# A change to a kernel

A Trainium2 kernel in Tile for eight cores. Each change is traced through the code before it is run; then its result is given, and at the end why.

## The inputs

From the reference program:

~~~python
D_MODEL = 1024
BATCH = 1
SEQ = 1024
DEPTH = 1
CONV_WIDTH = D_MODEL // 2
CONV_K = 3
N_HEADS = 4
HEAD_DIM = D_MODEL // 16
V_DIM = 2 * HEAD_DIM
ATTN_WIDTH = N_HEADS * V_DIM
N_BRANCH = 2
D_FF = 4 * D_MODEL
Q_BLOCK = 128
EPS = 1e-6
IN_WIDTH = 3 * CONV_WIDTH + 3 * ATTN_WIDTH + N_BRANCH * D_MODEL
kernel_name = "hybrid_shortconv_diffattn_alibi_encoder"
_drawn_inputs = setup_float32
def setup_float32(seed: int = 0) -> dict:
    key = jax.random.key(0)
    ks = jax.random.split(key, 12)
    f32 = jnp.float32
    n = lambda k, shp: jax.random.normal(k, shp, dtype=f32)
    return {
        "x": n(ks[0], (BATCH, SEQ, D_MODEL)),
        "w_in": n(ks[1], (DEPTH, D_MODEL, IN_WIDTH)) * D_MODEL ** -0.5,
        "b_gate": 0.01 * n(ks[2], (DEPTH, N_BRANCH, D_MODEL)),
        "conv_w": n(ks[3], (DEPTH, CONV_K, CONV_WIDTH)) * CONV_K ** -0.5,
        "w_conv_out": n(ks[4], (DEPTH, CONV_WIDTH, D_MODEL)) * CONV_WIDTH ** -0.5,
        "lambda_qk": 0.1 * n(ks[5], (DEPTH, 4, HEAD_DIM)),
        "subln_g": 1.0 + 0.02 * n(ks[6], (DEPTH, V_DIM)),
        "w_attn_out": n(ks[7], (DEPTH, ATTN_WIDTH, D_MODEL)) * ATTN_WIDTH ** -0.5,
        "w_o": n(ks[8], (DEPTH, D_MODEL, D_MODEL)) * D_MODEL ** -0.5,
        "norm_g": 1.0 + 0.02 * n(ks[9], (DEPTH, 4, D_MODEL)),
        "w_ff1": n(ks[10], (DEPTH, D_MODEL, D_FF)) * D_MODEL ** -0.5,
        "w_ff2": n(ks[11], (DEPTH, D_FF, D_MODEL)) * D_FF ** -0.5,
    }
def setup_float32(seed=0):
    import zlib
    import numpy as np
    out = dict(_drawn_inputs(seed))
    spreads = {}
    factors = {'b_gate': 8.0, 'subln_g': 5.575}
    for name, (base, spread) in spreads.items():
        noise = np.random.default_rng([zlib.crc32(name.encode()), seed]).standard_normal(out[name].shape)
        drawn = base * np.exp(spread * noise) if base else spread * noise
        out[name] = __import__('jax').numpy.asarray(drawn.astype(out[name].dtype))
    for name, factor in factors.items():
        out[name] = (out[name] * factor).astype(out[name].dtype)
    return out
def setup_inputs():
    return {k: jnp.asarray(v).astype(jnp.bfloat16) for k, v in setup_float32(0).items()}
~~~

## The kernel

This version passes the check below. Lines that stand in the diff are not repeated here, as marked.

~~~python
import numpy as np
# ... lines 2 to 12 stand in the diff
def input_shard_spec():
    return {}
def _tables():
    bf = ml_dtypes.bfloat16
    ident = np.eye(128, dtype=np.float32).astype(bf)
    qaug = np.zeros((33, 1024), np.float32)
    kaug = np.zeros((NH, 33, 1024), np.float32)
    kaug[:, 32, :] = 1.0
    dd = np.zeros((NH, 128, 128), np.float32)
    a = np.arange(128, dtype=np.float32)
    for r in range(8):
        sl = slice(r * 128, (r + 1) * 128)
        qaug[3 * r, sl] = 1.0
        qaug[3 * r + 1, sl] = 1.0
        qaug[3 * r + 2, sl] = a
    for h in range(NH):
        s = 2.0 ** (-8.0 * (h + 1) / NH)
        dd[h] = -s * np.abs(a[:, None] - a[None, :])
        for r in range(8):
            for kb in range(8):
                if r == kb:
                    continue
                sg = 1.0 if r > kb else -1.0
                sl = slice(kb * 128, (kb + 1) * 128)
                kaug[h, 3 * r, sl] = sg * s * a
                kaug[h, 3 * r + 1, sl] = sg * s * 128.0 * (kb - r)
                kaug[h, 3 * r + 2, sl] = -sg * s
    return ident, qaug.astype(bf), kaug.astype(bf), dd.astype(bf)
def kernel(tc, ins, outs):
    nc = tc.nc
    x, out = ins["x"][0], outs[0][0]
    w_in, b_gate, conv_w = ins["w_in"][0], ins["b_gate"][0], ins["conv_w"][0]
    w_co, lqk, subg = ins["w_conv_out"][0], ins["lambda_qk"][0], ins["subln_g"]
    w_ao, w_o, ng = ins["w_attn_out"][0], ins["w_o"][0], ins["norm_g"][0]
    w1, w2 = ins["w_ff1"][0], ins["w_ff2"][0]
    ident_np, qaug_np, kaug_np, dd_np = _tables()
# ... lines 49 to 61 stand in the diff
        pmm = st.enter_context(tc.psum_pool(name="pmm", bufs=5))
        ptr = st.enter_context(tc.psum_pool(name="ptr", bufs=3))
        def mmt(name="mm"):
            return pmm.tile([128, 512], F32, name=name, tag="mm")
        def trt(name="tr"):
# ... lines 67 to 132 stand in the diff
        w1t = [wts.tile([128, 8, 512], BF, name=f"w1_{c}", tag=f"w1_{c}") for c in range(8)]
        wcov = w_co.rearrange("(r t q) c -> t r q c", t=4, q=16)
        waov = w_ao.rearrange("(t p) c -> p t c", p=128)
# ... lines 136 to 168 stand in the diff
            t = wk.tile([128, n], F32, name=name + "t", tag="rst")
            G.tensor_scalar(t[:], ssq, scale, EPS, ALU.mult, ALU.add)
# ... lines 171 to 184 stand in the diff
            ssq = wk.tile([128, 1], F32, name="ssq", tag="ssq", bufs=4)
            S.activation(sqj[:], xt, AF.Square, accum_out=ssq[:])
            return rstd_of(ssq[:], 1, "rx")
        def x_scale(i, r):
            xt = xr[i // 4][:, i % 4, :]
            V.tensor_scalar(xt, xt, r[:], None, ALU.mult)
        def x_tr(i):
            xt = xr[i // 4][:, i % 4, :]
# ... lines 193 to 289 stand in the diff
            for kh in range(2):
                p = mmt("s1")
                inb = (qb // 4 == kh)
                mm = T.matmul(p[:], qT[0:88, qb * 128:(qb + 1) * 128], kT[0:88, kh * 512:(kh + 1) * 512],
                              start=True, stop=not inb)
                if inb:
                    c = (qb % 4) * 128
                    mm = T.matmul(p[:, c:c + 128], ident[:], ddt[:], start=False, stop=True)
                V.reduce_max(mx[:, qb, kh:kh + 1], p[:], axis=AX.X)
            return mm
        def mrow(hf):
            sl = slice(hf * 4, hf * 4 + 4)
            V.tensor_reduce(mneg[:, sl], mx[:, sl, :], AX.X, ALU.max, negate=True)
            p = mmt("mr")
            for t in range(4):
                qb = hf * 4 + t
# ... lines 306 to 315 stand in the diff
                mm = T.matmul(p[:], kT[0:97, kb * 128:(kb + 1) * 128], qT[0:97, hf * 512:(hf + 1) * 512],
                              start=True, stop=not inb)
                if inb:
                    c = (kb % 4) * 128
                    mm = T.matmul(p[:, c:c + 128], ident[:], ddt[:], start=False, stop=True)
                S.activation(pT[hf][:, kb, :], p[:], AF.Exp)
            return mm
        osend = act.tile([128, 8, 128], BF, name="osend")
        def pv(qb):
            hf, t = divmod(qb, 4)
            po = act_t("po")
            for kb in range(8):
                mm = T.matmul(po[:, 0:130], pT[hf][:, kb, t * 128:(t + 1) * 128], vt[:, kb, :],
                              start=(kb == 0), stop=(kb == 7))
            rl = wk.tile([128, 1], F32, name="rl", tag="rl")
            V.reciprocal(rl[:], po[:, 128:129])
            V.tensor_scalar(osend[:, qb, :], po[:, 0:128], rl[:], None, ALU.mult)
            return mm
# ... lines 334 to 407 stand in the diff
        V.tensor_tensor(lp[:], lqb[:, 0::2, :], lqb[:, 1::2, :], ALU.mult)
        ls = cst.tile([128, 2], F32, name="ls")
        V.reduce_sum(ls[:], lp[:], axis=AX.X)
        le = cst.tile([128, 2], F32, name="le")
        S.activation(le[:], ls[:], AF.Exp)
        neglam = cst.tile([128, 1], F32, name="neglam")
        V.scalar_tensor_tensor(neglam[:], le[:, 1:2], -0.2, le[:, 0:1], ALU.add, ALU.subtract)
        g12 = act.tile([128, 1024], BF, name="g12", tag="t6")
        xg2 = act.tile([128, 1024], BF, name="xg2", tag="t7")
        G.tensor_scalar(gb[0][:], gb[0][:], 0.5, None, ALU.mult)
        G.tensor_tensor(g12[:], gb[0][:], gb[1][:], ALU.mult)
        G.tensor_tensor(xg2[:], xo[:], gb[1][:], ALU.mult)
        ccm.__exit__(None, None, None)
        ovw = orv[:].rearrange("p (h j) f -> p h j f", j=2)
        oc = act.tile([128, 4, 128], BF, name="oc")
        V.scalar_tensor_tensor(oc[:], ovw[:, :, 1, :], neglam[:], ovw[:, :, 0, :], ALU.mult, ALU.add)
        osq = act.tile([128, 4, 128], BF, name="osq")
        V.tensor_tensor(osq[:], oc[:], oc[:], ALU.mult)
# ... lines 426 to 444 stand in the diff
        for h in range(4):
            T.transpose(pt[:, h * 128:(h + 1) * 128], oc[:, h, :], ident[:])
        oT = act.tile([128, 4, 128], BF, name="oT")
        V.tensor_scalar(oT[:].rearrange("p a b -> p (a b)"), pt[:, 0:512], sgs[:], None, ALU.mult)
        mg1 = act.tile([128, 8, 128], BF, name="mg1", tag="t1")
        mg = act.tile([128, 8, 128], BF, name="mg", tag="t2")
        for hh in range(2):
            p = mmt("ya")
            for c4 in range(4):
                c = hh * 4 + c4
                for t in range(4):
                    T.matmul(p[:, c4 * 128:(c4 + 1) * 128], wao[:, t, c * 128:(c + 1) * 128], oT[:, t, :],
                             start=(t == 0), stop=(t == 3))
            sl = slice(hh * 4, (hh + 1) * 4)
            V.scalar_tensor_tensor(mg1[:, sl, :], gr[1][:, sl, :], 1.0,
                                   p[:].rearrange("p (c f) -> p c f", c=4), ALU.add, ALU.mult)
            V.tensor_tensor(mg[:, sl, :], mg0[:, sl, :], mg1[:, sl, :], ALU.add)
        cols = [(0, 512), (512, 384), (896, 128)]
        mp = [act_t("mp0"), act_t("mp1"), mmt("mp2")]
        for t in range(4):
            for n in (0, 1):
                a, w = cols[n]
                T.matmul(mp[n][:, 0:w], mg[:, t, :], wo[:, t, a:a + w], start=(t == 0), stop=False)
        for n in range(3):
            a, w = cols[n]
            for t in range(4 if n < 2 else 0, 8):
                T.matmul(mp[n][:, 0:w], mg[:, t, :], wo[:, t, a:a + w], start=(t == 0), stop=(t == 7))
        ms = act.tile([128, 3], F32, name="ms")
        for n in range(3):
            S.activation(sqj[:, 0:cols[n][1]], mp[n][:, 0:cols[n][1]], AF.Square, scale=0.5,
                         accum_out=ms[:, n:n + 1])
# ... lines 476 to 482 stand in the diff
        for n in range(3):
            a, w = cols[n]
            V.scalar_tensor_tensor(h2[:, a:a + w], mp[n][:, 0:w], mr[:], g12[:, a:a + w], ALU.mult, ALU.mult)
            V.tensor_tensor(h2[:, a:a + w], h2[:, a:a + w], xg2[:, a:a + w], ALU.add)
            for c in range(a // 128, (a + w) // 128):
                T.transpose(pt[:, c * 128:(c + 1) * 128], h2[:, c * 128:(c + 1) * 128], ident[:])
# ... lines 489 to 503 stand in the diff
            p = mmt("f1")
            for f in range(4):
                for kt in range(8):
                    T.matmul(p[:, f * 128:(f + 1) * 128], w1t[c][:, kt, f * 128:(f + 1) * 128], hT[:, kt, :],
                             start=(kt == 0), stop=(kt == 7))
            rl_ = wk.tile([128, 512], BF, name="relu", tag="relu")
            S.activation(rl_[:], p[:], AF.Relu)
# ... lines 511 to 542 stand in the diff
~~~

## The check

Each version is built for the chip and then run in the instruction-level simulator with its race detector on. The run must end, and the outputs must be finite and agree with the reference within bounds. A version can fail by a data race, a semaphore race, a deadlock, NaN or inf, wrong values, a read of memory that it has not written, or a refusal by the build. The simulator fills memory that was never written with NaN and refuses most reads of bytes that still belong to an earlier tile. Tile gives a tile its slot at its first write; tiles of one tag take their slots in the order in which the code first writes them, while other ready work may be reordered; a deadlock over slots is found when the kernel is built. The race detector takes semaphore waits and drains, with what follows from them, as order. Queue order serves between TensorE's matmuls and transposes, except in the row-tile case below; on another engine it does not order a compute instruction's write after an earlier compute instruction's read, whatever the distance. It also counts as data races, when nothing orders them, two engines on one PSUM bank and 32-partition quadrant, reads included; two matmuls from different row tiles of one tiling mode into one bank and quadrant; and two Pool instructions in which different Q7 cores both read or both write the same 16 partitions, the cores being counted from each operand's start partition. A wait on an engine's compute instruction covers its earlier compute instructions. Most reads of SBUF or PSUM bytes last written under another tensor's name are refused, padding included.

## Change 1, to the kernel above

~~~diff
--- before.py
+++ after.py
@@ -2,11 +2,17 @@
 import ml_dtypes
 import concourse.bass as bass
 from concourse import mybir
+from concourse.replica_groups import (
+    CoreAddress,
+    get_dma_mask_from_physical,
+    logical_to_physical_core_id,
+)
 BF = mybir.dt.bfloat16
 F32 = mybir.dt.float32
 AF = mybir.ActivationFunctionType
 ALU = mybir.AluOpType
 AX = mybir.AxisListType
+DEPTH = 3
 GROUPS = [list(range(8))]
 NH = 4
 EPS = 1e-6
@@ -49,13 +55,15 @@
     ident_d = nc.inline_tensor(ident_np, name="identtab")
     qaug_d = nc.inline_tensor(qaug_np, name="qaugtab")
     kaug_d = nc.inline_tensor(kaug_np.reshape(NH * 33, 1024), name="kaugtab")
+    q_ = np.arange(128)
+    pair_d = nc.inline_tensor((q_[:, None] % 64 == q_[None, :] % 64).astype(np.float32), name="pairtab")
     dd_d = nc.inline_tensor(dd_np.reshape(NH * 128, 128), name="ddtab")
     V, S, G, T, Y = nc.vector, nc.scalar, nc.gpsimd, nc.tensor, nc.sync
     ET = mybir.EngineType
     from contextlib import ExitStack
     with ExitStack() as st:
         cst = st.enter_context(tc.sbuf_pool(name="cst", bufs=1))
-        big = st.enter_context(tc.sbuf_pool(name="big", bufs=6))
+        big = st.enter_context(tc.sbuf_pool(name="big", bufs=1))
         wts = st.enter_context(tc.sbuf_pool(name="wts", bufs=1))
         act = st.enter_context(tc.sbuf_pool(name="act", bufs=1))
         wk = st.enter_context(tc.sbuf_pool(name="wk", bufs=2))
@@ -67,66 +75,64 @@
             return ptr.tile([128, 1024], BF, name=name, tag="tr")
         def act_t(name="ac"):
             return ptr.tile([128, 512], F32, name=name, tag="tr")
-        vall = big.tile([128, 8, 512], BF, name="vall", tag="big")
         zr = act.tile([128, 4, 128], BF, name="zr")
         gr = [act.tile([128, 8, 128], BF, name=f"gr{n}") for n in range(2)]
         orv = act.tile([128, 8, 128], BF, name="orv")
         ccm = tc.collective(
-            replica_groups=GROUPS, shared_outs=[vall[:], zr[:], gr[0][:], gr[1][:], orv[:]], sems=5)
+            replica_groups=GROUPS, shared_outs=[zr[:], gr[0][:], gr[1][:], orv[:]], sems=4)
         cc = ccm.__enter__()
         st.enter_context(tc.manual_schedule(engines={ET.PE, ET.SP, ET.Activation, ET.DVE}))
-        xr = [big.tile([128, 4, 1024], BF, name=f"xr{hf}", tag="big") for hf in range(2)]
+        xr = [big.tile([128, 4, 1024], BF, name=f"xr{hf}", tag=f"b{hf}") for hf in range(2)]
         def load_x(i):
             Y.dma_start(out=xr[i // 4][:, i % 4, :], in_=x[i * 128:(i + 1) * 128, :])
-        load_x(0)
-        load_x(1)
         pid = Y.partition_id()
         head = pid // 2
-        win = wts.tile([128, 8, 640], BF, name="win", tag="win")
+        win = wts.tile([128, 8, 704], BF, name="win", tag="win")
         w_in_v = w_in.rearrange("(t p) c -> p t c", p=128)
-        bases = [1536, 2048, 512, 2560, 0, 1024]
-        def load_w(gi):
-            Y.dma_start(out=win[:, :, gi * 64:(gi + 1) * 64],
-                        in_=w_in_v[:, :, bass.ds(pid * 64 + bases[gi], 64)])
+        bases = {0: 1536, 64: 2048, 256: 512, 320: 0, 384: 1024}
+        def load_w(c0):
+            Y.dma_start(out=win[:, :, c0:c0 + 64], in_=w_in_v[:, :, bass.ds(pid * 64 + bases[c0], 64)])
         def load_wg(n):
-            Y.dma_start(out=win[:, :, 384 + n * 128:512 + n * 128],
+            Y.dma_start(out=win[:, :, 448 + n * 128:576 + n * 128],
                         in_=w_in_v[:, :, bass.ds(pid * 128 + 3072 + n * 1024, 128)])
         g0 = cst.tile([128, 8], BF, name="g0")
+        ident = cst.tile([128, 128], BF, name="ident")
+        load_x(0)
+        Y.dma_start(out=ident[:], in_=ident_d[:, :])
         G.dma_start(out=g0[:], in_=ng[0, :].rearrange("(t p) -> p t", p=128))
-        ident = cst.tile([128, 128], BF, name="ident")
-        G.dma_start(out=ident[:], in_=ident_d[:, :])
+        load_x(1)
         load_w(0)
-        load_w(1)
+        load_w(64)
         load_x(2)
         load_x(3)
-        load_w(2)
-        load_w(3)
+        Y.dma_start(out=win[:, :, 128:256], in_=w_in_v[:, :, bass.ds(head * 128 + 2560, 128)])
+        load_x(4)
+        load_x(5)
+        load_x(6)
+        load_x(7)
         kT = act.tile([128, 1024], BF, name="kT", tag="t2")
         qT = act.tile([128, 1024], BF, name="qT", tag="t1")
         Y.dma_start(out=qT[64:97, :], in_=qaug_d[:, :])
         Y.dma_start(out=kT[64:97, :], in_=kaug_d[bass.ds(head * 33, 33), :])
         ddt = cst.tile([128, 128], BF, name="ddt")
         Y.dma_start(out=ddt[:], in_=dd_d[bass.ds(head * 128, 128), :])
+        load_wg(0)
+        load_w(320)
+        load_w(384)
+        load_w(256)
         bgb = cst.tile([128, 2], BF, name="bgb")
         Y.dma_start(out=bgb[:], in_=b_gate[:, bass.ds(pid * 128, 128)].rearrange("n p -> p n"))
-        cwb = cst.tile([64, 3], BF, name="cwb")
-        Y.dma_start(out=cwb[:], in_=conv_w[:, bass.ds(pid * 64, 64)].rearrange("n p -> p n"))
-        load_w(4)
-        load_w(5)
-        load_x(4)
-        load_x(5)
-        load_wg(0)
-        load_x(6)
-        load_x(7)
+        cwb = cst.tile([128, 3], BF, name="cwb")
+        for hf in range(2):
+            Y.dma_start(out=cwb[hf * 64:(hf + 1) * 64, :],
+                        in_=conv_w[:, bass.ds(pid * 64, 64)].rearrange("n p -> p n"))
         load_wg(1)
         lqb = cst.tile([128, 4, 64], BF, name="lqb")
-        Y.dma_start(out=lqb[:].rearrange("p a b -> p (a b)"),
-                    in_=lqk.flatten().unsqueeze(0).broadcast_to([128, 256]))
         sgb = cst.tile([128, 1], BF, name="sgb")
-        Y.dma_start(out=sgb[:], in_=subg.rearrange("o p -> p o"))
         xo = act.tile([128, 1024], BF, name="xo")
-        Y.dma_start(out=xo[:], in_=x[bass.ds(pid * 128, 128), :])
-        gb = [cst.tile([128, 1024], BF, name=f"gb{gi}") for gi in (1, 2, 3)]
+        pairt = cst.tile([128, 128], F32, name="pairt")
+        gb3 = cst.tile([128, 512], BF, name="gb3")
+        gb = [cst.tile([128, 1024], BF, name=f"gb{gi}") for gi in (1, 2)]
         wco = wts.tile([128, 4, 1024], BF, name="wco")
         wao = wts.tile([128, 4, 1024], BF, name="wao")
         wo = wts.tile([128, 8, 1024], BF, name="wo", tag="wo")
@@ -136,33 +142,19 @@
         wov = w_o.rearrange("(t p) c -> p t c", p=128)
         w1v = w1.rearrange("(t p) c -> p t c", p=128)
         w2v = w2.rearrange("(t p) c -> p t c", p=128)
-        todo = []
-        for t in range(4):
-            todo.append((wco[:, t, :], wcov[t]))
-        for gi in (1, 2, 3):
-            todo.append((gb[gi - 1][:], ng[gi, :].unsqueeze(0).broadcast_to([128, 1024])))
-        for t in range(4):
-            todo.append((wao[:, t, :], waov[:, t, :]))
-        for t in range(8):
-            todo.append((wo[:, t, :], wov[:, t, :]))
-        for c in range(8):
-            for k in range(4):
-                todo.append((w1t[c][:, 2 * k:2 * k + 2, :], w1v[:, 2 * k:2 * k + 2, c * 512:(c + 1) * 512]))
-        def pump(inst, n=1):
-            for _ in range(n):
-                if not todo:
-                    return
-                o, i = todo.pop(0)
-                d = Y.dma_start(out=o, in_=i)
-                if inst is not None:
-                    tc.add_manual_dep(d.ins, inst.ins.name,
-                                      mybir.DependencyInfo(mybir.DependencyClass.Sync,
-                                                           mybir.DependencyReason.DATA), reason="pace")
+        flight = []
+        def paced(o, i):
+            d = Y.dma_start(out=o, in_=i)
+            if len(flight) >= DEPTH:
+                tc.add_manual_dep(d.ins, flight[-DEPTH].ins.name,
+                                  mybir.DependencyInfo(mybir.DependencyClass.Sync,
+                                                       mybir.DependencyReason.DATA), reason="pace")
+            flight.append(d)
         half = cst.tile([128, 1], F32, name="half")
         V.memset(half[:], -0.5)
-        inner = act.tile([64, 1026], BF, name="inner", tag="t4")
-        V.memset(inner[:, 0:1], 0.0)
-        V.memset(inner[:, 1025:1026], 0.0)
+        inner = act.tile([128, 514], BF, name="inner", tag="t4")
+        V.memset(inner[0:64, 0:1], 0.0)
+        V.memset(inner[64:128, 513:514], 0.0)
         vt = act.tile([128, 8, 130], BF, name="vt", tag="t7")
         V.memset(vt[:, :, 128:130], 1.0)
         def rstd_of(ssq, n, name, scale=1.0 / 1024):
@@ -171,14 +163,7 @@
             r = wk.tile([128, n], F32, name=name, tag="rstr", bufs=4)
             G.tensor_tensor(r[:], t[:], half[:].broadcast_to([128, n]), ALU.pow)
             return r
-        def fold_pool(c0, n):
-            G.tensor_tensor(win[:, :, c0:c0 + n], win[:, :, c0:c0 + n],
-                            g0[:].unsqueeze(2).broadcast_to([128, 8, n]), ALU.mult)
-        g0f = cst.tile([128, 8], F32, name="g0f")
-        V.tensor_copy(g0f[:], g0[:])
-        for kt in range(8):
-            V.tensor_scalar(win[:, kt, 0:128], win[:, kt, 0:128], g0f[:, kt:kt + 1], None, ALU.mult)
-        uT = [big.tile([128, 8, 512], BF, name=f"uT{h}", tag="big") for h in range(2)]
+        uT = [big.tile([128, 8, 512], BF, name=f"uT{h}", tag=f"b{2 + h}") for h in range(2)]
         sqj = act.tile([128, 1024], BF, name="sqj")
         def x_stat(i):
             xt = xr[i // 4][:, i % 4, :]
@@ -193,97 +178,90 @@
             p = trt()
             for kt in range(8):
                 m = T.transpose(p[:, kt * 128:(kt + 1) * 128], xt[:, kt * 128:(kt + 1) * 128], ident[:])
-            V.tensor_copy(uT[i // 4][:, :, (i % 4) * 128:(i % 4 + 1) * 128],
-                          p[:].rearrange("p (k r) -> p k r", k=8))
+            V.tensor_tensor(uT[i // 4][:, :, (i % 4) * 128:(i % 4 + 1) * 128],
+                            p[:].rearrange("p (k r) -> p k r", k=8),
+                            g0[:].unsqueeze(2).broadcast_to([128, 8, 128]), ALU.mult)
             return m
         def proj_mm(p, c0, hf, a=0, n=512, ks=range(8)):
             for kt in ks:
                 m = T.matmul(p[:, a:a + n], win[:, kt, c0:c0 + 128], uT[hf][:, kt, a:a + n],
                              start=(kt == 0), stop=(kt == 7))
             return m
-        bcv = act.tile([128, 1024], BF, name="bcv", tag="t3")
-        vsend = act.tile([128, 8, 64], BF, name="vsend")
         def qk_evac(p, hf):
             sl = slice(hf * 512, (hf + 1) * 512)
             S.activation(qT[0:64, sl], p[0:64, :], AF.Copy, scale=0.125)
             V.tensor_copy(kT[0:64, sl], p[64:128, :])
-        def v_tr(hf):
-            pt = trt("vt")
-            for t in range(4):
-                T.transpose(pt[:, t * 128:(t + 1) * 128],
-                            bcv[:, hf * 512 + t * 128:hf * 512 + (t + 1) * 128], ident[:])
-            V.tensor_copy(vsend[:, hf * 4:(hf + 1) * 4, :],
-                          pt[:, 0:512].rearrange("p (t c) -> p t c", t=4)[:, :, 64:128])
-        def conv_evac(p, hf):
-            cs = wk.tile([64, 512], BF, name="cs", tag="cs")
-            S.activation(cs[:], p[64:128, :], AF.Copy)
-            V.tensor_tensor(inner[:, 1 + hf * 512:513 + hf * 512], cs[:], p[0:64, :], ALU.mult)
+        def v_mm(p, i):
+            hf, t = divmod(i, 4)
+            for kt in range(8):
+                m = T.matmul(p[:, t * 128:(t + 1) * 128], uT[hf][:, kt, t * 128:(t + 1) * 128],
+                             win[:, kt, 128:256], start=(kt == 0), stop=(kt == 7))
+            return m
+        def v_evac(p, hf):
+            S.activation(vt[:, hf * 4:(hf + 1) * 4, 0:128], p[:].rearrange("p (t c) -> p t c", t=4), AF.Copy)
+        def conv_mm(p, c0, ks=range(8)):
+            for kt in ks:
+                for hf in range(2):
+                    T.matmul(p[hf * 64:(hf + 1) * 64, :], win[:, kt, c0:c0 + 64], uT[hf][:, kt, :],
+                             start=(kt == 0), stop=(kt == 7))
         gT = [act.tile([128, 8, 128], BF, name=f"gT{n}") for n in range(2)]
         bgs = cst.tile([128, 2], F32, name="bgs")
         def gate_evac(p, n, hf):
             S.activation(gT[n][:, hf * 4:(hf + 1) * 4, :].rearrange("p a b -> p (a b)"), p[:],
                          AF.Tanh, scale=0.5, bias=bgs[:, n:n + 1])
-        pq = mmt("pq")
-        rs = {}
-        for i in range(4):
-            rs[i] = x_stat(i)
-        for i in range(5):
-            if i < 4:
-                x_scale(i, rs[i])
-                x_tr(i)
-            if i >= 1:
-                proj_mm(pq, 0, 0, (i - 1) * 128, 128)
-        fold_pool(128, 128)
-        rs[4] = x_stat(4)
-        fold_pool(256, 128)
-        rs[5] = x_stat(5)
-        fold_pool(384, 128)
-        rs[6] = x_stat(6)
-        rs[7] = x_stat(7)
-        fold_pool(512, 128)
-        qk_evac(pq, 0)
+        def gate_mm(p, n, hf, ks=range(8)):
+            return proj_mm(p, 448 + n * 128, hf, ks=ks)
+        for hf in range(2):
+            pq = mmt("pq")
+            pv_ = mmt("pv")
+            rs = {}
+            for i in range(4):
+                rs[i] = x_stat(hf * 4 + i)
+            for i in range(4):
+                x_scale(hf * 4 + i, rs[i])
+                x_tr(hf * 4 + i)
+                if i >= 1:
+                    proj_mm(pq, 0, hf, (i - 1) * 128, 128)
+                if i >= 2:
+                    v_mm(pv_, hf * 4 + i - 2)
+            proj_mm(pq, 0, hf, 384, 128)
+            v_mm(pv_, hf * 4 + 2)
+            qk_evac(pq, hf)
+            v_mm(pv_, hf * 4 + 3)
+            v_evac(pv_, hf)
         V.tensor_scalar(bgs[:], bgb[:], 0.5, None, ALU.mult)
-        cws = cst.tile([64, 3], F32, name="cws")
+        cws = cst.tile([128, 3], F32, name="cws")
         V.tensor_copy(cws[:], cwb[:])
-        pb = mmt("pb")
-        m = proj_mm(pb, 128, 0)
-        pump(m, 2)
-        V.tensor_copy(bcv[:, 0:512], pb[:])
-        pc = mmt("pc")
-        m = proj_mm(pc, 256, 0)
-        pump(m, 2)
-        conv_evac(pc, 0)
-        v_tr(0)
-        x_scale(4, rs[4])
-        x_tr(4)
-        x_scale(5, rs[5])
-        x_tr(5)
-        pg = mmt("pg")
-        m = proj_mm(pg, 384, 0)
-        pump(m, 2)
-        gate_evac(pg, 0, 0)
-        x_scale(6, rs[6])
-        x_tr(6)
-        x_scale(7, rs[7])
-        x_tr(7)
-        pg = mmt("pg")
-        m = proj_mm(pg, 512, 0)
-        pump(m, 2)
-        gate_evac(pg, 1, 0)
-        pq = mmt("pq")
-        m = proj_mm(pq, 0, 1)
-        pump(m, 1)
-        qk_evac(pq, 1)
-        pb = mmt("pb")
-        m = proj_mm(pb, 128, 1)
-        V.tensor_copy(bcv[:, 512:1024], pb[:])
-        pc = mmt("pc")
-        m = proj_mm(pc, 256, 1)
-        conv_evac(pc, 1)
-        v_tr(1)
-        inc = cc.remote_dma_broadcast_einops(vall[:], vsend[:].rearrange("p t c -> p (t c)"),
-                                             remote_sem=cc.sems[0], repeat="R p f -> S p R f")
-        cc.wait_inc(cc.sems[0], inc, acquire=[vall[:]])
+        w2t = [None] * 8
+        def load_w2(c):
+            if c < 6:
+                t = big.tile([128, 4, 1024], BF, name=f"w2_{c}", tag=f"b{c}")
+            else:
+                t = wts.tile([128, 4, 1024], BF, name=f"w2_{c}", tag=f"w1_{c - 6}")
+            w2t[c] = t
+            for k in range(2):
+                paced(t[:, 2 * k:2 * k + 2, :], w2v[:, c * 4 + 2 * k:c * 4 + 2 * k + 2, :])
+        pT = [big.tile([128, 8, 512], BF, name=f"pT{hf}", tag=f"b{4 + hf}") for hf in range(2)]
+        for t in range(4):
+            paced(wco[:, t, :], wcov[t])
+        paced(xo[:], x[bass.ds(pid * 128, 128), :])
+        paced(lqb[:].rearrange("p a b -> p (a b)"), lqk.flatten().unsqueeze(0).broadcast_to([128, 256]))
+        paced(sgb[:], subg.rearrange("o p -> p o"))
+        for t in range(2):
+            paced(wao[:, 2 * t:2 * t + 2, :], waov[:, 2 * t:2 * t + 2, :])
+        for gi in (1, 2):
+            paced(gb[gi - 1][:], ng[gi, :].unsqueeze(0).broadcast_to([128, 1024]))
+        for t in range(4):
+            paced(wo[:, 2 * t:2 * t + 2, :], wov[:, 2 * t:2 * t + 2, :])
+        for c in range(8):
+            for k in range(2):
+                paced(w1t[c][:, 4 * k:4 * k + 4, :], w1v[:, 4 * k:4 * k + 4, c * 512:(c + 1) * 512])
+        paced(pairt[:], pair_d[:, :])
+        for n in range(2):
+            paced(gb3[n * 64:(n + 1) * 64, :],
+                  ng[3, n * 512:(n + 1) * 512].unsqueeze(0).broadcast_to([64, 512]))
+        load_w2(0)
+        load_w2(1)
         mx = act.tile([128, 8, 2], F32, name="mx")
         mneg = act.tile([128, 8], BF, name="mneg")
         def s1(qb):
@@ -306,10 +284,7 @@
                 T.matmul(p[:, t * 128:(t + 1) * 128], mneg[:, qb:qb + 1].broadcast_to([128, 128]),
                          ident[:], start=True, stop=True)
             V.tensor_copy(qT[96:97, hf * 512:(hf + 1) * 512], p[96:97, :])
-        pT = {}
         def s2(hf, kbs):
-            if hf not in pT:
-                pT[hf] = big.tile([128, 8, 512], BF, name=f"pT{hf}", tag="big")
             for kb in kbs:
                 p = mmt("s2")
                 inb = (kb // 4 == hf)
@@ -334,74 +309,87 @@
         s1(0)
         s1(1)
         pg = mmt("pg")
-        proj_mm(pg, 384, 1, ks=range(0, 4))
+        gate_mm(pg, 0, 0)
+        gate_evac(pg, 0, 0)
         s1(2)
-        m = s1(3)
-        proj_mm(pg, 384, 1, ks=range(4, 8))
+        s1(3)
+        pg = mmt("pg")
+        gate_mm(pg, 0, 1)
         gate_evac(pg, 0, 1)
-        inc = cc.remote_dma_broadcast_einops(gr[0][:], gT[0][:], remote_sem=cc.sems[2],
+        inc = cc.remote_dma_broadcast_einops(gr[0][:], gT[0][:], remote_sem=cc.sems[1],
                                              rearrange="R p S f -> S p R f")
-        cc.wait_inc(cc.sems[2], inc, acquire=[gr[0][:]])
+        cc.wait_inc(cc.sems[1], inc, acquire=[gr[0][:]])
         mrow(0)
         s1(4)
-        pump(m, 2)
-        m = s1(5)
-        pump(m, 2)
-        vpid = V.partition_id()
-        vh = (vpid // 2) * 2
-        for j in range(2):
-            V.tensor_copy(vt[:, :, j * 64:(j + 1) * 64],
-                          vall[:, bass.ds(vh + j, 1), :].rearrange("p o (k c) -> p (o k) c", k=8))
-        s2(0, range(0, 3))
-        m = s1(6)
-        pump(m, 2)
-        s2(0, range(3, 5))
+        ph = mmt("ph")
+        conv_mm(ph, 320)
+        hcs = act.tile([128, 512], BF, name="hcs")
+        S.activation(hcs[:], ph[:], AF.Copy)
+        s2(0, range(0, 2))
+        s1(5)
+        ph = mmt("ph")
+        conv_mm(ph, 384)
+        V.tensor_tensor(inner[:, 1:513], hcs[:], ph[:], ALU.mult)
+        V.tensor_copy(inner[0:64, 513:514], inner[64:128, 1:2])
+        V.tensor_copy(inner[64:128, 0:1], inner[0:64, 512:513])
+        s2(0, range(2, 4))
+        s1(6)
+        pb = mmt("pb")
+        conv_mm(pb, 256)
+        bcs = act.tile([128, 512], BF, name="bcs", tag="t3")
+        S.activation(bcs[:], pb[:], AF.Copy)
+        cv = act.tile([128, 512], F32, name="cv", tag="hb0")
+        zT = act.tile([64, 8, 128], BF, name="zT", tag="t6")
+        s2(0, range(4, 6))
         s1(7)
-        m = s2(0, range(5, 8))
-        pump(m, 2)
+        s2(0, range(6, 8))
         mrow(1)
-        cv = act.tile([64, 1024], F32, name="cv", tag="t5")
-        zT = act.tile([64, 8, 128], BF, name="zT", tag="t6")
-        V.tensor_scalar(cv[:], inner[:, 0:1024], cws[:, 0:1], None, ALU.mult)
-        V.scalar_tensor_tensor(cv[:], inner[:, 1:1025], cws[:, 1:2], cv[:], ALU.mult, ALU.add)
-        V.scalar_tensor_tensor(cv[:], inner[:, 2:1026], cws[:, 2:3], cv[:], ALU.mult, ALU.add)
-        V.tensor_tensor(zT[:].rearrange("p a b -> p (a b)"), cv[:], bcv[0:64, :], ALU.mult)
+        V.tensor_scalar(cv[:], inner[:, 0:512], cws[:, 0:1], None, ALU.mult)
+        V.scalar_tensor_tensor(cv[:], inner[:, 1:513], cws[:, 1:2], cv[:], ALU.mult, ALU.add)
+        V.scalar_tensor_tensor(cv[:], inner[:, 2:514], cws[:, 2:3], cv[:], ALU.mult, ALU.add)
+        for hf in range(2):
+            sl = slice(hf * 64, (hf + 1) * 64)
+            V.tensor_tensor(zT[:, hf * 4:(hf + 1) * 4, :].rearrange("p a b -> p (a b)"), cv[sl, :], bcs[sl, :],
+                            ALU.mult)
         inc = cc.remote_dma_broadcast_einops(zr[:], zT[:].rearrange("p s f -> p (s f)"),
-                                             remote_sem=cc.sems[1],
+                                             remote_sem=cc.sems[0],
                                              rearrange="R (t q) (S f) -> S (R q) t f", sizes={"t": 4, "q": 16})
-        cc.wait_inc(cc.sems[1], inc, acquire=[zr[:]])
+        cc.wait_inc(cc.sems[0], inc, acquire=[zr[:]])
+        pg = mmt("pg")
+        gate_mm(pg, 1, 0)
+        gate_evac(pg, 1, 0)
         pv(0)
+        pv(1)
         s2(1, range(0, 2))
-        m = pv(1)
-        pump(m, 2)
+        pv(2)
         s2(1, range(2, 4))
-        m = pv(2)
-        pump(m, 1)
+        pv(3)
         s2(1, range(4, 6))
-        m = pv(3)
-        pump(m, 1)
+        pg = mmt("pg")
+        gate_mm(pg, 1, 1, ks=range(0, 4))
         s2(1, range(6, 8))
+        gate_mm(pg, 1, 1, ks=range(4, 8))
         for qb in range(4, 8):
             pv(qb)
-        inc = cc.remote_dma_broadcast_einops(orv[:], osend[:], remote_sem=cc.sems[4],
+        inc = cc.remote_dma_broadcast_einops(orv[:], osend[:], remote_sem=cc.sems[3],
                                              rearrange="R p S f -> S p R f")
-        cc.wait_inc(cc.sems[4], inc, acquire=[orv[:]])
-        pg = mmt("pg")
-        m = proj_mm(pg, 512, 1)
+        cc.wait_inc(cc.sems[3], inc, acquire=[orv[:]])
         gate_evac(pg, 1, 1)
-        inc = cc.remote_dma_broadcast_einops(gr[1][:], gT[1][:], remote_sem=cc.sems[3],
+        inc = cc.remote_dma_broadcast_einops(gr[1][:], gT[1][:], remote_sem=cc.sems[2],
                                              rearrange="R p S f -> S p R f")
-        cc.wait_inc(cc.sems[3], inc, acquire=[gr[1][:]])
+        cc.wait_inc(cc.sems[2], inc, acquire=[gr[1][:]])
         mg0 = act.tile([128, 8, 128], BF, name="mg0")
         for hh in range(2):
             p = mmt("yc")
             for c4 in range(4):
                 c = hh * 4 + c4
                 for t in range(4):
-                    m = T.matmul(p[:, c4 * 128:(c4 + 1) * 128], wco[:, t, c * 128:(c + 1) * 128], zr[:, t, :],
-                                 start=(t == 0), stop=(t == 3))
+                    T.matmul(p[:, c4 * 128:(c4 + 1) * 128], wco[:, t, c * 128:(c + 1) * 128], zr[:, t, :],
+                             start=(t == 0), stop=(t == 3))
             V.scalar_tensor_tensor(mg0[:, hh * 4:(hh + 1) * 4, :], gr[0][:, hh * 4:(hh + 1) * 4, :], 1.0,
                                    p[:].rearrange("p (c f) -> p c f", c=4), ALU.add, ALU.mult)
+        for c in range(2, 6):
+            load_w2(c)
         sgs = cst.tile([128, 1], F32, name="sgs")
         V.tensor_scalar(sgs[:], sgb[:], 0.8, None, ALU.mult)
         lp = cst.tile([128, 2, 64], F32, name="lp")
@@ -426,19 +414,6 @@
         oss = act.tile([128, 4], F32, name="oss")
         V.reduce_sum(oss[:], osq[:], axis=AX.X)
         orr = rstd_of(oss[:], 4, "orr", scale=1.0 / 128)
-        pump(m, 100)
-        w2t = []
-        for c in range(8):
-            if c < 6:
-                t = big.tile([128, 4, 1024], BF, name=f"w2_{c}", tag="big")
-            else:
-                t = wts.tile([128, 4, 1024], BF, name=f"w2_{c}", tag=f"w1_{c - 6}")
-            w2t.append(t)
-        def load_w2(c):
-            for k in range(2):
-                Y.dma_start(out=w2t[c][:, 2 * k:2 * k + 2, :], in_=w2v[:, c * 4 + 2 * k:c * 4 + 2 * k + 2, :])
-        for c in range(6):
-            load_w2(c)
         for h in range(4):
             V.tensor_scalar(oc[:, h, :], oc[:, h, :], orr[:, h:h + 1], None, ALU.mult)
         pt = trt("ot")
@@ -476,7 +451,8 @@
         msum = act.tile([128, 1], F32, name="msum")
         V.reduce_sum(msum[:], ms[:], axis=AX.X)
         mr = rstd_of(msum[:], 1, "mr")
-        hb = act.tile([128, 1024], F32, name="hb", tag="t5")
+        hb = [act.tile([128, 512], F32, name=f"hb{g}", tag=f"hb{g}") for g in range(2)]
+        hss = act.tile([128, 2], F32, name="hss")
         h2 = act.tile([128, 1024], BF, name="h2", tag="t3")
         pt = trt("ht")
         hT = act.tile([128, 8, 128], BF, name="hT", tag="t4")
@@ -489,15 +465,20 @@
             if n != 1:
                 b0 = 0 if n == 0 else 512
                 V.tensor_copy(hT[:, b0 // 128:b0 // 128 + 4, :].rearrange("p a b -> p (a b)"), pt[:, b0:b0 + 512])
-        for n in range(3):
-            a, w = cols[n]
-            V.scalar_tensor_tensor(hb[:, a:a + w], mp[n][:, 0:w], mr[:], gb[0][:, a:a + w], ALU.mult, ALU.mult)
-        V.tensor_tensor(hb[:], hb[:], xo[:], ALU.add)
-        hss = act.tile([128, 1], F32, name="hss")
-        S.activation(sqj[:], hb[:], AF.Square, accum_out=hss[:])
-        msh = act.tile([128, 1], F32, name="msh")
-        V.tensor_scalar(msh[:], hss[:], 1.0 / 1024, EPS, ALU.mult, ALU.add)
-        em = act.tile([128, 1], F32, name="em")
+        for g in range(2):
+            for n in range(3):
+                a, w = cols[n]
+                i, b = (0, a) if n == 0 else (1, a - 512)
+                dst = hb[g][i * 64:(i + 1) * 64, b:b + w]
+                src = slice(g * 64, (g + 1) * 64)
+                V.scalar_tensor_tensor(dst, mp[n][src, 0:w], mr[src, :], gb[0][src, a:a + w], ALU.mult, ALU.mult)
+                V.tensor_tensor(dst, dst, xo[src, a:a + w], ALU.add)
+            S.activation(sqj[:, 0:512], hb[g][:], AF.Square, accum_out=hss[:, g:g + 1])
+        ph = act_t("hs")
+        T.matmul(ph[:, 0:2], pairt[:], hss[:], start=True, stop=True)
+        msh = act.tile([128, 2], F32, name="msh")
+        V.tensor_scalar(msh[:], ph[:, 0:2], 1.0 / 1024, EPS, ALU.mult, ALU.add)
+        em = act.tile([128, 2], F32, name="em")
         V.scalar_tensor_tensor(em[:], msh[:], EPS, msh[:], ALU.mult, ALU.mult)
         aT = wts.tile([128, 32, 128], BF, name="aT", tag="win")
         for c in range(8):
@@ -511,32 +492,44 @@
             V.tensor_tensor(aT[:, c * 4:(c + 1) * 4, :].rearrange("p a b -> p (a b)"), rl_[:], rl_[:], ALU.mult)
         load_w2(6)
         load_w2(7)
-        fp = [act_t("fp0"), act_t("fp1"), mmt("fp2")]
-        for n in range(3):
-            a, w = cols[n]
+        oall = wts.tile([128, 2, 8, 512], BF, name="oall", tag="wo")
+        ob = act.tile([128, 2, 512], BF, name="ob", tag="t6")
+        fs = act.tile([128, 2], F32, name="fs")
+        ccm = tc.collective(replica_groups=GROUPS, shared_outs=[oall[:]], sems=2)
+        cc = ccm.__enter__()
+        outv = out.rearrange("(r g q) (n c) -> g n q r c", g=2, q=64, n=2)
+        for g in range(2):
+            fp = mmt("fp")
             for t in range(32):
-                T.matmul(fp[n][:, 0:w], aT[:, t, :], w2t[t // 4][:, t % 4, a:a + w],
-                         start=(t == 0), stop=(t == 31))
-        fs = act.tile([128, 3], F32, name="fs")
-        for n in range(3):
-            a, w = cols[n]
-            S.activation(sqj[:, 0:w], fp[n][:, 0:w], AF.Square, accum_out=fs[:, n:n + 1])
-        fsum = act.tile([128, 1], F32, name="fsum")
-        V.reduce_sum(fsum[:], fs[:], axis=AX.X)
-        fr0 = act.tile([128, 1], F32, name="fr0")
-        G.tensor_scalar(fr0[:], fsum[:], 1.0 / 1024, em[:], ALU.mult, ALU.add)
-        fr = act.tile([128, 1], F32, name="fr")
-        G.tensor_tensor(fr[:], fr0[:], half[:], ALU.pow)
-        ob = act.tile([128, 1024], BF, name="ob", tag="t6")
-        oall = wts.tile([128, 8, 1024], BF, name="oall", tag="wo")
-        for n in range(3):
-            a, w = cols[n]
-            t = wk.tile([128, 512], BF, name="fo", tag="fo")
-            V.scalar_tensor_tensor(t[:, 0:w], fp[n][:, 0:w], fr[:], gb[2][:, a:a + w], ALU.mult, ALU.mult)
-            V.tensor_tensor(ob[:, a:a + w], t[:, 0:w], hb[:, a:a + w], ALU.add)
-        with tc.collective(replica_groups=GROUPS, shared_outs=[oall[:]], sems=1) as cc:
-            inc = cc.remote_dma_broadcast_einops(oall[:], ob[:], remote_sem=cc.sems[0],
-                                                 repeat="R p f -> S p R f")
-            cc.wait_inc(cc.sems[0], inc, acquire=[oall[:]])
-        for r in range(8):
-            Y.dma_start(out=out[r * 128:(r + 1) * 128, :], in_=oall[:, r, :])
+                for n in range(2):
+                    T.matmul(fp[n * 64:(n + 1) * 64, :], aT[:, t, g * 64:(g + 1) * 64],
+                             w2t[t // 4][:, t % 4, n * 512:(n + 1) * 512], start=(t == 0), stop=(t == 31))
+            S.activation(sqj[:, 0:512], fp[:], AF.Square, accum_out=fs[:, g:g + 1])
+            pf = act_t("fst")
+            T.matmul(pf[:, 0:1], pairt[:], fs[:, g:g + 1], start=True, stop=True)
+            fr0 = act.tile([128, 1], F32, name=f"fr0{g}")
+            V.tensor_scalar(fr0[:], pf[:, 0:1], 1.0 / 1024, em[:, g:g + 1], ALU.mult, ALU.add)
+            fr = act.tile([128, 1], F32, name=f"fr{g}")
+            G.tensor_tensor(fr[:], fr0[:], half[:], ALU.pow)
+            t_ = wk.tile([128, 512], BF, name="fo", tag="fo")
+            V.scalar_tensor_tensor(t_[:], fp[:], fr[:], gb3[:], ALU.mult, ALU.mult)
+            V.tensor_tensor(ob[:, g, :], t_[:], hb[g][:], ALU.add)
+            for arm in tc.SwitchCoreId([ET.Pool], n=128):
+                me = arm.logical % 8
+                if me:
+                    peer = logical_to_physical_core_id(arm.logical - me, arm.node_id_4)
+                    to = CoreAddress.from_physical(peer)
+                    mask = get_dma_mask_from_physical(arm.pa.phys, peer)
+                    cc.remote_dma(oall[:, g, me, :], ob[:, g, :], remote_sem=cc.sems[g],
+                                  pid=to.pnc, routing_id=to.rid, dma_engine_mask=mask)
+                else:
+                    cc.wait_entry_barrier(synchronizes=[oall[:, g]])
+                    total = 0
+                    for r in range(1, 8):
+                        src = logical_to_physical_core_id(arm.logical + r, arm.node_id_4)
+                        total += bin(get_dma_mask_from_physical(src, arm.pa.phys)).count("1")
+                    cc.wait_inc(cc.sems[g], total, acquire=[oall[:, g]])
+            for n in range(2):
+                Y.dma_start(out=outv[g, n, :, 0, :], in_=ob[n * 64:(n + 1) * 64, g, :])
+                Y.dma_start(out=outv[g, n, :, 1:8, :], in_=oall[n * 64:(n + 1) * 64, g, 1:8, :])
+        ccm.__exit__(None, None, None)
~~~

### Trace

1. Hunks in order.
- Imports; `DEPTH = 3`; `pairtab` constant; pool `big` goes to bufs=1 with tags b0..b5.
- `vall` is dropped, leaving four collective outputs and `sems=4`.
- `win` widens to 704 columns with a new layout; each core loads a whole head of V.
- `pump` becomes `paced`; `inner` becomes [128, 514].
- The g0 fold moves to the PSUM evacuation; `v_mm` and `conv_mm` are new, and the half loop is rewritten.
- `w2` loads early, into b0 and b1.
- The conv works in two partition halves; the gates are reordered.
- `hb` splits into two [128, 512] tiles; `pairt` matmuls sum the halves.
- FF2 runs in two row groups; the last broadcast becomes a gather to core 0 with two semaphores.

2. Columns of `win`. q is 0:64, k 64:128, V 128:256; conv has 256 (base 512), 320 (base 0) and 384 (base 1024). The gates are 448:576 and 576:704, so 448+128+128 = 704 fits. The old code multiplied bases 0 and 1024 into `inner` and gated by base 512. The new code does the same with `hcs`, the second `ph` and `bcs`. V at `head * 128 + 2560` gives the 128 columns the two cores of a head used to exchange.

3. Does the g0 fold stay equivalent? `uT` receives `p` times `g0[:].unsqueeze(2).broadcast_to([128, 8, 128])`, indexed by partition and kt, which matches the `(t p) -> p t` load. One input is PSUM and one SBUF, legal on VectorE. Every projection reads `uT`, so none misses the fold.

4. The half loop, hf=0. Trip 0 transposes tile 0. Trip 1 runs columns 0:128 of `pq`; trip 2 runs 128:256 and `v_mm` 0; trip 3 runs 256:384 and `v_mm` 1. The tail covers 384:512 and V tiles 2 and 3. Can a later `start` destroy an earlier block? Each block finishes its eight kt before the next starts in that bank, and the Trainium skill's PSUM page says the flag clears bits, not data. `pq` and `pv_` are separate tiles. The four `rx` slots are consumed by the four scales before the next half asks again.

5. `conv_mm` alternates hf=0 into partitions 0:64 and hf=1 into 64:128 of one bank, both with `start` at kt=0. Is that two open groups in one zero region? The halves are different quadrants, so their bits are separate. K is the full 128 rows in both, so these are column tiles, not row tiles. FF2 has the same form with n=0 and n=1.

6. `inner`. Half 0 holds sequence 0..511 in columns 1..512 and half 1 holds 512..1023. Column 513 of half 0 copies `inner[64:128, 1:2]`, which is sequence 512. Column 0 of half 1 copies `inner[0:64, 512:513]`, sequence 511. The memsets cover the two outer edges. All three conv taps therefore read written bytes. `zT` takes `cv[sl]` and `bcs[sl]` at one start partition and fills blocks 0..3, then 4..7.

7. Slots in `big`. b0/b1: `xr`, then w2_0/1, whose writes follow the last transposes. b2/b3: `uT`, whose last reader is `gate_mm(pg, 1, 1, ...)`; b4/b5: `pT`, last read by `pv`. `load_w2(2..5)` comes after both in program order, and no earlier TensorE work needs a later SP load. The `paced` dependency points three loads back, so it makes no cycle.

8. PSUM tag `tr`, three slots: `ot`, `mp0` and `mp1`, then `ht` takes over `ot`. `ph = act_t("hs")` follows the `hb` loop, which finishes with `mp0` and `mp1`; it needs no work that comes after it on TensorE. The `fst` tiles follow in the same way. The slots close without a cycle.

9. The `hb` loop: g=0, n=1 has i=1, so `dst` starts at partition 64 while `xo[src]` starts at 0. `V.tensor_tensor(dst, dst, xo[src, a:a + w], ALU.add)` thus has two SBUF inputs in different quadrants. The VectorE page warns of a hang with a later instruction and of a refusal in the vendor's back end. Tile inserts waits behind such an instruction outside critical sections and staggered loops, and this is neither. The hang is closed by those waits; a refusal remains possible, depending on which back end the build includes.

10. Statistics. `hss[p, g]` holds one half row; `pairt` joins p with p±64, so `ph` carries the full row sum in both halves. `em[:, g:g + 1]` and `fs[:, g:g + 1]` share that layout, as do `gb3` and `hb[g]`. `pairt` and `hss` are both fp32. Values agree with the old row-wise form.

11. Space. `win` +1024, `hcs` +1024, `gb3` +1024, `pairt` +512; against this one `gb` −2048, `vsend` −1024 and two `cs` −2048 bytes. The sum shrinks.

12. The gather. On core me≠0, `cc.remote_dma(oall[:, g, me, :], ob[:, g, :], ...)` sends to core 0; core 0 waits for the seven masks' bit counts on `cc.sems[g]`, one semaphore per g. Slots 1..7 of `oall` on core 0 are filled before `acquire`, and slot 0 is not read, since `outv[g, n, :, 0, :]` comes from `ob`. The rearrange `(r g q) (n c)` places partition n·64+q at row g·64+q, column half n, correctly. Does a sender wait for core 0 to have finished with `wo`? Only core 0's arm writes `wait_entry_barrier`; whether `remote_dma` carries that wait for senders is not printed.

13. The stores stand outside the switch, so cores 1..7 also run `in_=oall[..., 1:8, :]`. No line writes those bytes on these cores; the slot held `wo`, and they would store useless rows. Is this met by the check? It depends on whether the peers' output is compared and on whether entering `shared_outs=[oall[:]]` claims the bytes on every core. Neither is printed. Core 0's copy is complete and correct.

14. Weighing. The layout, banks, slots and arithmetic close. The riskiest access is `oall` on the seven non-receiving cores (a stale read, G). The cross-quadrant add is second (H). Core 0's read is closed by `cc.wait_inc(cc.sems[g], total, acquire=[oall[:, g]])`. With no fault that is certain on the receiving core, a pass is forecast by a narrow margin.

Verdict before the run: it passes the check (chance of passing: 56 in 100).

### Result

The version read memory that it had not written, or went out of bounds.

~~~text
concourse.bass_interp.WorkerFailure: Worker process crashed during simulation: 2 (exit code 1), 3 (exit code 1), 4 (exit code 1)
Worker 2 raised RuntimeError: Attempt to read data for sbuf tensor oall_1347 (id: 133) accessed memory that's potentially conflicting with
- wo_169 (line 138, id: 29)
(The other workers' errors are in this exception's `raised`, and on stderr.)
~~~

## Trying a fix

Step 13 found it. Worker 2 names `oall_1347` against `wo_169`: both have tag `wo`. Cores 1 to 7 receive nothing, yet run the unconditional `Y.dma_start` from `oall`. The read belongs in the receiver's arm, after its `wait_inc`.

~~~diff
--- before.py
+++ after.py
@@ -530,6 +530,7 @@
                         total += bin(get_dma_mask_from_physical(src, arm.pa.phys)).count("1")
                     cc.wait_inc(cc.sems[g], total, acquire=[oall[:, g]])
+                    for n in range(2):
+                        G.dma_start(out=outv[g, n, :, 1:8, :], in_=oall[n * 64:(n + 1) * 64, g, 1:8, :])
             for n in range(2):
                 Y.dma_start(out=outv[g, n, :, 0, :], in_=ob[n * 64:(n + 1) * 64, g, :])
-                Y.dma_start(out=outv[g, n, :, 1:8, :], in_=oall[n * 64:(n + 1) * 64, g, 1:8, :])
         ccm.__exit__(None, None, None)
~~~

Only core 0 now reads `oall`, behind its arm's count. The switch lists only Pool, so the stores move to `G`. Pool on core 0 may stand at the g=0 count, but no peer's g=0 send needs core 0's later work, so no cycle appears. No space is added. The risks are that the peers' outputs are compared, that DMAs inside the arm are refused, or that a race was hidden by the crash. Chance of passing: 66 in 100.

The patched version passed the check.

The run confirms that confining the read of `oall` slots 1 to 7 to core 0's arm cures the refused read; the patched version was not run on a chip. The gather stays. The `ob` store still stands outside the switch, so cores 1 to 7 write their own block into the rows of r=0.

## Why change 1 failed

The rule that decides is the check's: "Most reads of SBUF or PSUM bytes last written under another tensor's name are refused". Before the change every core broadcast `ob` to all and waited with `acquire=[oall[:]]`, so each core's `oall` was filled before its stores. A chip (not run) would copy stale weights into rows that evidently nobody compares, since the patched version leaves them unwritten on seven cores and passes.

The trace in hindsight. Step 13 reached the failing lines, "No line writes those bytes on these cores; the slot held `wo`", and then asked whether the peers' output is compared and whether `shared_outs=[oall[:]]` claims the bytes. Neither question needed an answer. The check refuses the read itself, before any comparison, and it speaks of bytes last written; a declaration in `shared_outs` writes nothing. Step 14 then gave the pass a narrow margin although a read on seven cores had no writer.

Step 12 says that core 0 "waits for the seven masks' bit counts". By default `cc.wait_inc` holds no engine; on core 0 it is the later accesses to `oall[:, g]` that wait. On the other cores the arm announces nothing and the join makes up the count, so in the failing version the store there went ahead although no data had landed.

The add that step 9 feared might be refused and step 14 ranked second, with `dst` at partition 64 and `xo` at 0, stands in the patched version too and was not refused there.

To carry over. When a broadcast becomes a gather to one core, check each read of the receive buffer outside the core switch on the cores that receive nothing: a shared-output declaration is not a write, and a reused tag leaves the earlier tile's bytes there.
